# A change to a kernel

A Trainium2 kernel in raw Bass. Each change is traced through the code before it is run; then its result is given, and at the end why.

## The inputs

From the reference program:

~~~python
D_MODEL = 1024
BATCH = 1
SEQ = 1024
DEPTH = 1
N_MIXERS = 2
EPS = 1e-6
ATT_Q_HEADS = 16
ATT_KV_HEADS = 4
ATT_GROUP = ATT_Q_HEADS // ATT_KV_HEADS
ATT_HEAD_DIM = 64
WINDOW = 128
ATT_BLOCK = 128
REL_BUCKETS = 32
REL_MAX_DIST = 128
RET_HEADS = 4
RET_QK_DIM = D_MODEL // RET_HEADS
RET_V_DIM = 2 * RET_QK_DIM
RET_CHUNK = 128
ROPE_BASE = 10000.0
FFN_HIDDEN = -(-8 * D_MODEL // (3 * 256)) * 256
CHUNK = 64
N_MOD = 6
M_HEADS = 4
M_QK_DIM = 128
M_V_DIM = 256
M_QK_WIDTH = M_HEADS * M_QK_DIM
M_V_WIDTH = M_HEADS * M_V_DIM
CONV_WIDTH = 4
A_HEADS = 8
Q_LORA = 384
KV_LORA = 256
QK_NOPE = 128
QK_ROPE = 64
V_HEAD = 128
A_V_WIDTH = A_HEADS * V_HEAD
ROPE_THETA = 10000.0
Q_BLOCK = 128
N_BRANCHES = 2
IN_SIZES = (M_QK_WIDTH, M_QK_WIDTH, M_V_WIDTH, M_V_WIDTH, M_HEADS, M_HEADS,
            Q_LORA, KV_LORA, QK_ROPE, N_BRANCHES * D_MODEL)
D_IN = sum(IN_SIZES)
IN_SPLIT_POINTS = tuple(sum(IN_SIZES[:i + 1]) for i in range(len(IN_SIZES) - 1))
N_GROUPS = 4
def setup_inputs(seed=0):
    out = dict(first_inputs(seed))
    for name, value in second_inputs(seed + 1).items():
        if name != "x":
            out[name + "_2"] = value
    return out
def setup_inputs(seed=0):
    import zlib
    import numpy as np
    out = dict(_drawn_inputs(seed))
    spreads = {}
    factors = {'att_sink': 64.0,
     'mix_norm_pre': 3.931,
     'mix_norm_post': 2.864,
     'ffn_norm_pre': 2.675,
     'ffn_norm_post': 3.423,
     'mod_b_2': 3.458,
     'norm1_g_2': 8.0,
     'conv_b_2': 8.0,
     'igate_b_2': 64.0,
     'fgate_b_2': 7.545,
     'q_norm_g_2': 8.0,
     'kv_norm_g_2': 8.0,
     'w_uq_2': 3.751,
     'norm2_g_2': 5.39,
     'b_group_2': 7.762,
     'b_router_2': 8.0,
     'final_norm_g_2': 7.517}
    for name, (base, spread) in spreads.items():
        noise = np.random.default_rng([zlib.crc32(name.encode()), seed]).standard_normal(out[name].shape)
        drawn = base * np.exp(spread * noise) if base else spread * noise
        out[name] = __import__('jax').numpy.asarray(drawn.astype(out[name].dtype))
    for name, factor in factors.items():
        out[name] = (out[name] * factor).astype(out[name].dtype)
    return out
~~~

## The kernel

This version passes the check below. Parts that the changes do not touch are left out, as marked.

~~~python
from contextlib import ExitStack
import numpy as np
import concourse.bass as bass
from concourse import mybir
F32 = mybir.dt.float32
F32R = mybir.dt.float32r
I32 = mybir.dt.int32
U32 = mybir.dt.uint32
ACT = mybir.ActivationFunctionType
ALU = mybir.AluOpType
AX = mybir.AxisListType
P = 128
D = 1024
KD = D // P
S = 1024
# ... lines 16 to 19 left out
KF = FFN // P
# ... lines 21 to 23 left out
A_AT = X_AT + 32 * KIB
B_AT = A_AT + 64 * KIB
# ... lines 26 to 30 left out
class Chip:
    def __init__(self, nc, ctx):
        self.nc, self.sems = nc, []
        self.psum = ctx.enter_context(nc.psum_tensor("psum", [P, 8, HALF], F32))
        at = C_AT
        self.ones = self.place("ones", [P, P], F32, at)
        self.ident = self.place("ident", [P, P], F32, at + 512)
# ... lines 38 to 41 left out
        self.eps = self.place("eps", [P, 1], F32, at + 2176)
        self.x = self.place("x_res", [P, KD, S], F32, X_AT)
    def place(self, name, shape, dt, at):
        return self.nc.alloc_sbuf_tensor_at(name, shape, dt, offset=at)
    def sem(self, name):
# ... lines 47 to 52 stand in the diff
        self.nc.all_engine_barrier()
    def weights(self, name, kw, raw_at=None):
        at = W_AT if raw_at else W_AT + 8 * kw
        raw = self.place(name + "_w_raw", [P, 2, kw], F32, raw_at or W_AT)
        hi = self.place(name + "_w_hi", [P, 2, kw], F32R, at)
        lo = self.place(name + "_w_lo", [P, 2, kw], F32R, at + 8 * kw)
        return raw, hi, lo
    def weights_in_turns(self, name, kw, raw_at):
        raw = self.place(name + "_w_raw", [P, 2, kw], F32, raw_at)
        both = self.place(name + "_w_split", [P, 2, 2, kw], F32R, W_AT)
        return raw, both[:, :, 0, :], both[:, :, 1, :]
class FirstWeights:
    def __init__(self, chip, name, w_dram, kw, hi, lo, raw=None):
        self.chip, self.w_dram, self.hi, self.lo = chip, w_dram, hi, lo
        self.raw = chip.place(name + "_first_raw", [P, kw], F32, FREE_AT + 5 * KIB)[:] if raw is None else raw
# ... lines 68 to 79 left out
class NextProduct:
    EARLY = 6
    def __init__(self, chip, name, w_dram, w, halves, early=EARLY):
        self.early = early
        self.nc, self.w_dram, self.halves = chip.nc, w_dram, halves
        self.raw, self.hi, self.lo = (t[:, 0, :] for t in w)
        self.arrived, self.hi_made, self.lo_made = (chip.sem(f"{name}_next_{x}") for x in ("arrived", "hi_made", "lo_made"))
    def on_sp(self, sp):
        sp.dma_start(self.raw, self.w_dram[0, :, :]).then_inc(self.arrived, 16)
    def on_act(self, act):
        self.halves.round(range(0, 1))
        act.wait_ge(self.arrived, 16)
        self.nc.scalar.copy(self.hi, self.raw).then_inc(self.hi_made, 1)
        self.halves.round(range(1, self.early))
    def on_pool(self, pool):
        pool.wait_ge(self.hi_made, 1)
        self.nc.gpsimd.tensor_tensor(self.lo, self.raw, self.hi.bitcast(F32), ALU.subtract).then_inc(self.lo_made, 1)
    def on_dve(self, dve):
        self.halves.subtract(dve, range(0, self.early))
class LaterModulation:
    TILES, SPLIT = 8, 5
    def __init__(self, chip, name, w_dram, cond_at, mod_at, places, cols=384, slots=1):
        self.chip, self.w_dram, self.cond_at, self.mod_at, self.COLS, self.slots = chip, w_dram, cond_at, mod_at, cols, slots
# ... lines 103 to 110 left out
    def on_sp(self, sp, j, u):
# ... lines 112 to 125 left out
    def on_dve(self, dve, j, u):
# ... lines 127 to 145 left out
    def turn(self, pe, t, slot):
        pe.wait_ge(self.summed, KD * t + KD + KD * self.slots)
        n = self.COLS // P
        for m in range(n):
            mm = pe.matmul(self.chip.psum[:, 4, ds(n * t + m)], self.acc[slot][:, m * P:(m + 1) * P], self.chip.ones[:, 0:1],
# ... lines 151 to 167 left out
def rstd_steps(chip, name, width, n, bank, summed, out):
# ... lines 169 to 171 left out
    def on_dve(dve):
# ... lines 173 to 175 left out
    def on_act(act):
        act.wait_ge(summed, 1)
        nc.scalar.activation(out[:], sums, ACT.Sqrt, scale=1.0 / width, bias=chip.eps[:, 0:1]).then_inc(root, 1)
    return on_dve, on_act
def norm_modulate(chip, name, xs, n_k, n, load_x=None, update=None, gain=None, scale_col=None, shift_col=None,
# ... lines 181 to 192 left out
    if update:
        y, y_acc, *y_gate = update
# ... lines 195 to 197 left out
    def full(k):
        return whole[:, k, :] if whole is not None else ring[k % 4][:]
# ... lines 200 to 206 left out
    def free_ring(engine, k):
        if whole is None and k >= 4:
            engine.wait_ge(q["hi"], k - 3)
            engine.wait_ge(q["lo"], k - 3)
    with nc.Block() as block:
        @block.sync
        def _(sp):
            if beside:
                beside[0](sp)
            if load_x is not None:
                for u in range(4):
                    sp.dma_start(xs[:, 2 * u:2 * u + 2, :], load_x[:, 2 * u:2 * u + 2, :]).then_inc(x_in[u], 16)
            if store_x is not None:
# ... lines 220 to 222 left out
        def _(pe):
            if update:
                for h in range(nh):
                    mm = nc.tensor.matmul(chip.psum[:, 2 + h, :], chip.ones[:], y_acc[:, h * HALF:(h + 1) * HALF], start=True, stop=True)
                mm.then_inc(y_summed, 1)
            if gain is None:
# ... lines 229 to 231 left out
            for i in range(pairs):
# ... lines 233 to 236 left out
                for h in range(nh):
                    mm = nc.tensor.matmul(chip.psum[:, h, :], chip.ones[:], ring[2 * i % 4][:, h * HALF:(h + 1) * HALF],
# ... lines 239 to 241 left out
        def _(act):
            if update:
                act1(act)
            if gain is None:
                return
            for k in range(n_k):
                if load_x is not None:
                    act.wait_ge(x_in[k // 2], 16)
                if update:
# ... lines 251 to 257 left out
            for k in range(n_k):
                if k % 2 == 0:
                    act.wait_ge(q["t"], k + 1)
                    free_ring(act, k)
                    if scale_col is not None:
# ... lines 263 to 266 left out
                if whole is None:
# ... lines 268 to 270 left out
        def _(dve):
            if gain is not None:
                if scale_col is not None:
# ... lines 274 to 278 left out
            if update:
# ... lines 280 to 295 left out
            if gain is None:
# ... lines 297 to 305 left out
            for k in range(n_k + 2):
                if k < n_k:
# ... lines 308 to 311 left out
                    if k % 2 == 1:
                        dve.wait_ge(q["t"], n_t)
                        free_ring(dve, k)
                        if scale_col is not None:
                            nc.vector.tensor_scalar(full(k), tt[k % 4][:], coef[:, k:k + 1],
                                                    chip.mod[:, shift_col + k:shift_col + k + 1], ALU.mult, ALU.add).then_inc(q["full_d"], 1)
                        else:
# ... lines 319 to 327 stand in the diff
    n_kc = n_k // chunks
    w_raw, w_hi, w_lo = w or chip.weights(name, n_kc * P, raw_at)
    ready = 1 if w else 0
    w_in = [chip.sem(f"{name}_w_in0"), second_in or chip.sem(f"{name}_w_in1")]
    hi_made, lo_made, used = chip.sem(name + "_w_hi_made"), chip.sem(name + "_w_lo_made"), chip.sem(name + "_used")
    first_lo = chip.sem(name + "_first_lo")
    per = 2 * chunks
    two_early = halves is not None and halves.splits
    own_first = two_early and halves.pair
    second_early = halves is not None and halves.between is not None
# ... lines 338 to 340 left out
    tail = chunks * (n_m - 2 * (n_pairs - 1))
    def pairs(engine, body, unroll=False):
        if unroll:
# ... lines 344 to 349 left out
    def tiles(engine, j, steps, work):
        for u in range(steps // chunks):
            work(engine, j, u, sums(u), used, chunks * (2 * j + u + 1) + 2)
    with nc.Block() as block:
        @block.sync
        def _(sp):
# ... lines 356 to 363 left out
            def body(j, is_last, steps):
                for v in range(steps):
                    load(per * j + v, v % 2)
                    if on_sp and v % chunks == chunks - 1:
                        on_sp(sp, j, v // chunks)
            def loaded_body():
                for v in range(2 if second_in else 1, per):
                    load(v, v % 2)
                    if on_sp and v // chunks == 1 and v % chunks == 0:
                        on_sp(sp, 0, 0)
            def body_behind_loaded():
                for v in range(per):
                    load(per + v, v % 2)
                    if on_sp and v == 0:
                        on_sp(sp, 0, 1)
                    if second_sp and v % chunks == chunks - 1:
                        second_sp(sp, v // chunks)
                    if on_sp and v % chunks == chunks - 1:
                        on_sp(sp, 1, v // chunks)
# ... lines 383 to 392 left out
            if following:
                sp.wait_ge(hi_made, per * (n_pairs - 1) + tail + 1)
                sp.wait_ge(lo_made, per * (n_pairs - 1) + tail + 1)
                following.on_sp(sp)
# ... lines 397 to 399 left out
        def _(act):
            def split(slot, s, arrived):
                act.wait_ge(w_in[slot], arrived)
                act.wait_ge(used, s + 1)
                if second_free and isinstance(s, int) and s == 1:
                    second_free(act)
                nc.scalar.copy(w_hi[:, slot, :], w_raw[:, slot, :]).then_inc(hi_made, 1)
            if halves and halves.splits:
                halves.on_act(act, lambda slot=0: split(slot, slot, 16))
            else:
                if not ready:
                    split(0, 0, 16)
                if halves:
                    halves.on_act(act, (lambda: split(1, 1, 16)) if second_early else None)
            if "act" in start:
                start["act"](act)
            def body(j, is_last, steps):
                for v in range(steps):
                    if not (is_last and v == steps - 1) and not ((two_early or second_early) and isinstance(j, int) and j == 0 and v == 0):
                        split((v + 1) % 2, per * j + v + 1, 16 * (chunks * j + (v + 1) // 2 + 1))
                    if on_act and v % chunks == chunks - 1:
                        u = v // chunks
                        on_act(act, j, u, sums(u), used, chunks * (2 * j + u + 1) + 2)
            if second_early and not unroll:
# ... lines 424 to 427 left out
            else:
                pairs(act, body, unroll)
# ... lines 430 to 435 left out
        def _(pool):
            if "pool" in start:
                start["pool"](pool)
            def body(j, is_last, steps, first=False):
                for v in range(steps):
                    if first and v == 0:
# ... lines 442 to 446 left out
                    parts = 4 if chunks > 1 else 1
                    width = n_kc * P // parts
                    for part in range(parts):
                        cols = slice(part * width, (part + 1) * width)
                        last = nc.gpsimd.tensor_tensor(w_lo[:, v % 2, cols], w_raw[:, v % 2, cols], w_hi[:, v % 2, cols].bitcast(F32),
                                                       ALU.subtract)
                    last.then_inc(lo_made, 1)
                    if on_pool and v % chunks == chunks - 1:
                        u = v // chunks
                        on_pool(pool, j, u, sums(u), used, chunks * (2 * j + u + 1) + 2)
            body(0, False, per, first=True)
# ... lines 458 to 460 left out
            if following:
                following.on_pool(pool)
# ... lines 463 to 465 left out
        def _(dve):
# ... lines 467 to 469 left out
            if halves and halves.splits:
                halves.on_dve(dve, split_first)
            else:
                if not ready:
                    split_first()
                if halves:
                    halves.on_dve(dve)
            if "dve" in start:
                start["dve"](dve)
            if on_dve:
                pairs(dve, lambda j, is_last, steps: tiles(dve, j, steps, on_dve), unroll)
# ... lines 481 to 484 left out
                end["dve"](dve)
        @block.tensor
        def _(pe):
            pe.sem_inc(used, 2)
            pe.sem_inc(hi_made, 2 + ready)
# ... lines 490 to 495 stand in the diff
                    pe.wait_ge(lo_made, per * j + v + 3)
                    if c == 0:
                        banks_read(pe, j, u)
                    for k in range(n_kc):
                        for p3, (w, a) in enumerate(((w_hi, hi), (w_hi, lo), (w_lo, hi))):
                            if first:
                                halves.on_pe(pe, u, c * n_kc + k, p3)
                            for h in range(nh):
                                mm = nc.tensor.matmul(chip.psum[:, 2 * u + h, :], w[:, v % 2, k * P:(k + 1) * P],
                                                      (a[u] if isinstance(a, tuple) else a)[:, c * n_kc + k, h * HALF:(h + 1) * HALF],
                                                      start=(c == 0 and k == 0 and p3 == 0),
                                                      stop=(c == chunks - 1 and k == n_kc - 1 and p3 == 2))
                    mm.then_inc(used, 1)
                    if on_pe and c == chunks - 1:
# ... lines 510 to 514 left out
            elif halves and unroll and chunks > 1:
                for j in range(n_pairs):
                    body(j, j == n_pairs - 1, tail if j == n_pairs - 1 else per, first=j == 0)
            elif halves:
                body(0, False, per, first=True)
                with pe.Fori(1, n_pairs - 1) as j:
                    body(j, False, per)
                body(n_pairs - 1, True, tail)
            else:
# ... lines 524 to 533 stand in the diff
    squared, added, copied, coef_made = (chip.sem(f"{name}_{x}") for x in ("squared", "added", "copied", "coef_made"))
    x_in = chip.sem(name + "_x_in")
    def start_sp(sp):
        if beside:
            beside.start_sp(sp)
    def start_pe(pe):
# ... lines 540 to 551 left out
    y_ring = [chip.place(f"{name}_y{u}", [P, n], F32, FREE_AT + (7 + 4 * u) * KIB) for u in range(2)] if spill is not None else None
    y_sent = [chip.sem(f"{name}_y_sent{u}") for u in range(2)]
    def end_act(act):
        if spill is not None:
            for u in range(2):
                act.wait_ge(y_sent[u], 16 * KD // 2)
    def on_pe(pe, j, u):
        if beside:
            beside.on_pe(pe, j, u)
        if other:
            other.on_pe(pe, 2 * j + u)
    def end_sp(sp):
        if load_x is not None:
            sp.dma_start(chip.x[:], load_x).then_inc(x_in, 16)
            sp.wait_ge(x_in, 16)
    def on_act(act, j, u, sums, used, done):
        if gate_col is not None and u == 0 and not (isinstance(j, int) and j > 0):
            act.wait_ge(coef_made, 1)
        if following and 2 * j + u == KD - 1:
            act.wait_ge(used, done - 1)
            following.on_act(act)
# ... lines 573 to 575 left out
        if gate_col is None:
            nc.scalar.copy(tile_of(y, 2 * j + u), sums).then_inc(copied, 1)
        elif spill is None:
            nc.scalar.activation(tile_of(y, 2 * j + u), sums, ACT.Identity, scale=coef[:, ds(2 * j + u)]).then_inc(copied, 1)
        else:
# ... lines 581 to 584 left out
            act.dma_start(spill[2 * j + u, :, :], y_ring[u][:]).then_inc(y_sent[u], 16)
        if other:
            other.on_act(act, 2 * j + u)
    def start_dve(dve):
        if gate_col is not None:
# ... lines 590 to 592 left out
    def on_dve(dve, j, u, sums, used, done):
        if beside:
            beside.on_dve(nc.vector, j, u)
        if following and 2 * j + u == KD - 1:
            following.on_dve(dve)
        dve.wait_ge(squared, 2 * j + u + 1)
        dve.wait_ge(added, 2 * j + u + 1)
        nc.vector.tensor_tensor(acc[:], acc[:], sq[1 - u][:], ALU.add).then_inc(added, 1)
        if other:
            other.on_dve(dve, 2 * j + u)
    gemm(chip, name, w_dram, KD, n_k, hi, lo, n, lambda pe, j, u: pe.wait_ge(copied, 2 * j + u + 1),
# ... lines 604 to 610 stand in the diff
    G_LAST_AT = X_AT + 28 * KIB
    FIRST_ORDER = ("gate_a", "gate_b")
    ORDER = ("sum2", "sum1", "sum3", "sum4", "up_b")
    def __init__(self, chip, w_dram, w_out_dram, w_out, y, y_acc, x_dram, g_dram, m2_dram, s0_dram):
        self.chip, self.nc, self.w_dram, self.y, self.y_acc, self.x_dram = chip, chip.nc, w_dram, y, y_acc, x_dram
# ... lines 616 to 646 left out
        self.w_out = w_out
        self.out_raw = place("fi_out_raw", [P, KF // 2 * P], F32, A_AT + 56 * KIB)
        self.w_out_dram = w_out_dram
# ... lines 650 to 678 left out
    def on_sp(self, sp, early):
# ... lines 680 to 710 left out
        sp.dma_start(self.out_raw[:], self.w_out_dram[0, :, :]).then_inc(q["out_in"], 16)
# ... lines 712 to 729 left out
    def on_pe(self, pe):
        q, chip, mm_ = self.q, self.chip, self.nc.tensor.matmul
# ... lines 732 to 750 left out
        for half in range(2):
            mm_(chip.psum[:, 1 + half, :], chip.ones[:], self.y_acc[:, half * HALF:(half + 1) * HALF], start=True, stop=True)\
                .then_inc(q["y_summed"], 1)
        for k in range(KD):
            pe.wait_ge(q["squared"], k + 1)
            mm_(chip.psum[:, 3, :], chip.ones[:], self.sq[k % 2][:], start=(k == 0), stop=(k == KD - 1)).then_inc(q["used"], 1)
        for j in range(0, KF, 2):
            if j == 6:
                pe.wait_ge(q["added"], KD - 1)
                mm_(chip.psum[:, 5, :], chip.ones[:], self.sq_sum[:], start=True, stop=True).then_inc(q["summed1"], 1)
# ... lines 761 to 789 left out
    def on_act(self, act, early):
        q, nc, chip = self.q, self.nc, self.chip
# ... lines 792 to 898 left out
        for j in range(KF):
# ... lines 900 to 912 left out
            if j == 2:
                act.wait_ge(q["out_in"], 16)
                nc.scalar.copy(self.w_out[1][:, 0, :], self.out_raw[:]).then_inc(q["out_hi"], 1)
    def on_dve(self, dve, early):
        q, v, chip = self.q, self.nc.vector, self.chip
# ... lines 918 to 931 left out
        def update(k, half):
# ... lines 933 to 989 left out
        for k in range(KD):
            update(k, 0)
# ... lines 992 to 1010 left out
        for n in range(2 * KF):
# ... lines 1012 to 1019 left out
            elif n <= 10:
                if n <= 8:
                    update(n - 1, 1)
# ... lines 1023 to 1041 left out
        for j in range(KF):
# ... lines 1043 to 1093 left out
            if j == 2:
                dve.wait_ge(q["out_hi"], 1)
                v.tensor_tensor(self.w_out[2][:, 0, :], self.out_raw[:], self.w_out[1][:, 0, :].bitcast(F32), ALU.subtract)\
# ... lines 1097 to 1102 left out
    def run(self, early, second_in):
        q = self.q
        with self.nc.Block() as block:
            @block.sync
            def _(sp):
                store = self.on_sp(sp, early)
# ... lines 1109 to 1111 left out
                sp.dma_start(self.w_out[0][:, 1, :], self.w_out_dram[1, :, :]).then_inc(second_in, 16)
# ... lines 1113 to 1118 left out
            def _(act):
                self.on_act(act, early)
            @block.vector
            def _(dve):
                self.on_dve(dve, early)
class LoadTiles:
    def __init__(self, tiles, free, until):
        self.tiles, self.free, self.until = tiles, free, until
    def on_act(self, act, m):
        if 1 <= m <= len(self.tiles.tiles):
            self.tiles.load(act, lambda: act.wait_ge(self.free, self.until), (m - 1,))
    def on_dve(self, dve, m):
        pass
    def on_pe(self, pe, m):
        pass
class UpdateAndNorm:
    def __init__(self, chip, acc, y_dram, gain, scale_col, shift_col, x_dram):
        self.chip, self.acc, self.y_dram, self.gain, self.scale_col, self.shift_col, self.x_dram = \
# ... lines 1137 to 1149 left out
    def load_rows(self, sp, part):
# ... lines 1151 to 1153 left out
    def on_act(self, act, m):
# ... lines 1155 to 1171 left out
    def on_dve(self, dve, m):
# ... lines 1173 to 1208 left out
    def on_pe(self, pe, m):
        if m == 0:
            self.chip.nc.tensor.matmul(self.chip.psum[:, 5, :], self.chip.ones[:], self.acc[:], start=True, stop=True)\
                .then_inc(self.y_summed, 1)
        elif m == 5:
            pe.wait_ge(self.added, 7)
            self.chip.nc.tensor.matmul(self.chip.psum[:, 5, :], self.chip.ones[:], self.sum[:], start=True, stop=True)\
                .then_inc(self.summed, 1)
class LastNorm:
# ... lines 1218 to 1222 left out
        self.chip, self.y, self.y_acc, self.gain, self.scale_col, self.shift_col = chip, y, y_acc, gain, scale_col, shift_col
# ... lines 1224 to 1238 left out
    def first_pair(self, pe, w_hi, w_lo, hi, lo, w_lo_made, used):
        chip, mm_ = self.chip, self.chip.nc.tensor.matmul
        def products(u, k, h, start, stop, waits=None):
            for p3, (w, a) in enumerate(((w_hi, hi), (w_hi, lo), (w_lo, hi))):
                if waits is not None and p3 < 2:
# ... lines 1244 to 1254 left out
        mm_(chip.psum[:, 4, :], chip.ones[:], self.y_acc[:], start=True, stop=True).then_inc(self.y_summed, 1)
        early(range(0, 2))
        for k in range(KD):
            pe.wait_ge(self.squared, k + 1)
            mm_(chip.psum[:, 5, :], chip.ones[:], self.sq[k % 4][:], start=(k == 0), stop=(k == KD - 1)).then_inc(self.used, 1)
# ... lines 1260 to 1264 left out
    def on_act(self, act, split):
        chip = self.chip
# ... lines 1267 to 1294 left out
    def on_dve(self, dve, split_first):
        chip, v = self.chip, self.chip.nc.vector
# ... lines 1297 to 1331 left out
SECOND_EARLY = 8
def ffn(chip, w_in_dram, w_out_dram, mod_w_dram, att_y, att_acc, y_dram, x_dram, g_dram, m2_dram, s0_dram):
    w_out = chip.weights_in_turns("ffo", KF // 2 * P, A_AT + 16 * KIB)
# ... lines 1335 to 1337 left out
    gate_up = Sevenths(chip, w_in_dram, w_out_dram, w_out, att_y, att_acc, x_dram, g_dram, m2_dram, s0_dram)
    first = TileHalves(chip, "ff0g", g_dram[0], gate_up.g_sent[0],
                       ((range(0, 3), A_AT + 56 * KIB), (range(3, 7), A_AT), (range(7, 11), A_AT + 8 * KIB), (range(11, 15), X_AT + 16 * KIB),
                        (range(15, 19), A_AT), (range(19, 21), X_AT + 24 * KIB)),
                       g[0][:, :, 0, :], g[0][:, :, 1, :], first=Sevenths.EARLY, between=11,
                       last=(gate_up.g_last, gate_up.q["g0_made"], KF))
    second_in = chip.sem("ff0o_second_in")
    gate_up.run(first, second_in)
    second = TileHalves(chip, "ff1g", g_dram[1], gate_up.g_sent[1],
                        ((range(0, 6), X_AT), (range(6, 11), X_AT + 12 * KIB), (range(11, 16), X_AT + 22 * KIB), (range(16, 22), A_AT)),
                        g[1][:, :, 0, :], g[1][:, :, 1, :], first=SECOND_EARLY, between=SECOND_EARLY + 3)
    def later(half):
        return LaterModulation(chip, f"ff{half}m", mod_w_dram[8 * half:8 * half + 8, :, :], KD, (6 + 3 * half) * KD,
# ... lines 1351 to 1363 stand in the diff
BAND = 3 * P
BIG = -8.0e30
def token_major(chip, pe, a_hi, a_lo, w_hi, w_lo, n_k, width, before, summed, bank=0):
    nc = chip.nc
    for n in range(NB):
# ... lines 1369 to 1384 left out
        self.hi_made, self.lo_made = chip.sem("ba_hi_made"), chip.sem("ba_lo_made")
# ... lines 1386 to 1396 left out
def opening(chip, A, h_hi, h_lo, v, bias, bias_table_dram, weights):
# ... lines 1398 to 1429 left out
    with nc.Block() as block:
# ... lines 1431 to 1464 left out
        def _(pool):
            nc.gpsimd.memset(chip.ones[:], 1.0).then_inc(q["made"], 1)
            nc.gpsimd.memset(chip.eps[:], EPS).then_inc(q["made"], 1)
            nc.gpsimd.memset(chip.ident[:], 0.0).then_inc(q["zeroed"], 1)
            pool.wait_ge(q["zeroed"], 1)
            nc.gpsimd.affine_select(out=chip.ident[:], in_=chip.ident[:], compare_op=ALU.not_equal,
# ... lines 1471 to 1474 left out
        def _(pe):
            pe.wait_ge(q["made"], 3)
            for i in range(KD // 2):
                pe.wait_ge(q["paired"], i + 1)
                for n in range(2):
                    mm = nc.tensor.matmul(chip.psum[:, n, :], chip.ones[:], half(ring[2 * i % 4], n),
# ... lines 1481 to 1499 left out
            for n in range(2):
                mm = nc.tensor.matmul(chip.psum[0:1, n, :], chip.ones[:, 0:1], half(acc[:], n), start=False, stop=True)
            mm.then_inc(q["sh_rows"], 1)
            pe.wait_ge(q["sc_row"], 1)
            for m in range(KD):
                mm = nc.tensor.matmul(chip.psum[:, 5, SC + m:SC + m + 1], sc_row[0:1, m * P:(m + 1) * P], chip.ones[0:1, 0:1],
# ... lines 1506 to 1508 left out
            for m in range(KD):
                mm = nc.tensor.matmul(chip.psum[:, 6, SH + m:SH + m + 1], sh_row[0:1, m * P:(m + 1) * P], chip.ones[0:1, 0:1],
# ... lines 1511 to 1615 left out
def band_attention(chip, weights, sink_dram, h_hi, h_lo, bias, v, y, ahead):
# ... lines 1617 to 1654 left out
    with nc.Block() as block:
# ... lines 1656 to 1755 left out
        def _(pe):
# ... lines 1757 to 1779 left out
            def turn(j):
                nk = band(unit(j)[2])[1]
                for i in range(2):
# ... lines 1783 to 1786 left out
                    for c in range(nk):
                        mm = nc.tensor.transpose(chip.psum[:, TURN + i, c * P:(c + 1) * P],
                                                 pr[u % 6][:, 1 + c * P:1 + (c + 1) * P], chip.ident[:])
# ... lines 1790 to 1813 left out
class Halves:
    splits = False
    def __init__(self, chip, name, y, hi, lo, n_k, slot=0, first=0, between=None):
        self.between = between
        self.nc, self.y, self.hi, self.lo, self.n_k, self.slot, self.first = chip.nc, y, hi, lo, n_k, slot, first
        self.hi_made, self.lo_made = chip.sem(name + "_hi_made"), chip.sem(name + "_lo_made")
# ... lines 1820 to 1827 left out
    def on_act(self, act, second=None):
        if second:
            self.round(range(self.first, self.between))
            second()
            self.round(range(self.between, self.n_k))
        else:
            self.round(range(self.first, self.n_k))
    def on_dve(self, dve):
        self.subtract(dve, range(self.first, self.n_k))
# ... lines 1837 to 1839 left out
class LateHalves(Halves):
    def __init__(self, chip, name, y, hi, lo, n_k, steps, y_made, slot):
        super().__init__(chip, name, y, hi, lo, n_k, slot, between=5)
        self.steps, self.y_made = steps, y_made
    def on_act(self, act, second=None):
        for k in range(self.n_k):
            if k == self.between:
                second()
                act.wait_ge(self.y_made, 4 * XH + 1)
            self.nc.scalar.copy(self.hi[:, k, :], self.y[:, k, :]).then_inc(self.hi_made, 1)
    def on_dve(self, dve):
        for step in self.steps:
            step(dve, XH - 1, 1)
        super().on_dve(dve)
class TileHalves(Halves):
    def __init__(self, chip, name, g_dram, sent, groups, hi, lo, first, between, last=None):
        self.last = last
        super().__init__(chip, name, None, hi, lo, KF, first=first, between=between)
# ... lines 1858 to 1862 left out
    def raw(self, k):
        if self.last and k == KF - 1:
            return self.last[0][:]
# ... lines 1866 to 1874 left out
    def round(self, ks):
        for k in ks:
            if self.last and k == KF - 1:
                self.nc.scalar.wait_ge(self.last[1], self.last[2])
# ... lines 1879 to 1889 left out
def latents(chip, A, h_hi, h_lo, lat, ckv_hi, ckv_lo, key_hi, key_lo, table, sums, weights, halves, kept):
    nc = chip.nc
    KEY, GATES, CQ = KV_K, KV_K + 1, KV_K + 2
    raw_at = B_AT + 40 * KIB
# ... lines 1894 to 1909 left out
    def on_act(act, j, u, sums, used, done):
# ... lines 1911 to 1925 left out
    def on_dve(dve, j, u, sums, used, done):
# ... lines 1927 to 1958 left out
    def on_pe(pe, j, u):
        m = 2 * j + u
        if m == KEY:
            pe.wait_ge(q["paired"], 1)
            for h in range(2):
                mm = nc.tensor.matmul(chip.psum[:, 4 + h, :], chip.ones[:], sq[0][:, h * HALF:(h + 1) * HALF], start=True, stop=True)
# ... lines 1965 to 1970 left out
    gemm(chip, "lat", A["w_lat"], N_LAT, KD, h_hi, h_lo, S, lambda pe, j, u: pe.wait_ge(q["copied"], 2 * j + u + 1),
         on_act=on_act, on_dve=on_dve, on_pe=on_pe, start={"act": start_act},
         raw_at=raw_at, halves=halves, unroll=True)
class KeptRemainder:
# ... lines 1975 to 1978 left out
    def load(self, sp, first, end):
        sp.dma_start(self.tile[:, first:end, :].bitcast(F32), self.dram[:, first:end, :]).then_inc(self.back, 16)
# ... lines 1981 to 1990 left out
        self.w_in, self.hi_made, self.lo_made, self.vw_in, self.vw_hi = \
# ... lines 1992 to 2010 left out
        self.chip, self.w_dram, self.table_dram, self.kept = chip, w_dram, table_dram, kept
# ... lines 2012 to 2022 left out
        self.w_in, self.w_hi, self.w_lo, self.table_in, self.projected, self.made, self.hi_made, self.lo_made = \
# ... lines 2024 to 2089 left out
def latent_attention(chip, weights, queries, cq_raw, cq_sums, cq, ckv, key, y, ahead):
    nc = chip.nc
    WQ, WK = weights.WQ, weights.WK
    w_hi, w_lo, hi_made, lo_made = weights.hi, weights.lo, weights.hi_made, weights.lo_made
# ... lines 2094 to 2131 left out
    with nc.Block() as block:
# ... lines 2133 to 2289 left out
        def _(pe):
# ... lines 2291 to 2323 left out
            def turn(t):
# ... lines 2325 to 2329 left out
                for c in range(t % NB + 1):
                    mm = nc.tensor.transpose(chip.psum[:, TURN + c // 4, (c % 4) * P:(c % 4 + 1) * P],
                                             pr[t % 3][:, c * P:(c + 1) * P], chip.ident[:])
# ... lines 2333 to 2344 left out
            for i in range(2 * NB):
# ... lines 2346 to 2354 left out
                if i == 1:
                    for part in range(2):
                        for n in range(2):
                            mm = nc.tensor.matmul(chip.psum[:, 4 + n, :], chip.ones[:], cq_sums[part][:, n * HALF:(n + 1) * HALF],
# ... lines 2359 to 2385 left out
class GateRows:
    ONE, LI, F, T, B, G, M = range(7)
    def __init__(self, chip, gates, bias_dram, rows_dram, g_cols, first):
        self.chip, self.gates, self.bias_dram, self.rows_dram, self.g_cols = chip, gates, bias_dram, rows_dram, g_cols
        self.first = first
# ... lines 2391 to 2399 left out
    def on_act(self, act, j, u):
# ... lines 2401 to 2419 left out
        elif (j, u) == (7, 0):
            act.wait_ge(self.stored, 48)
            act.dma_start(self.g_blocks[:], self.rows_dram[2, :, :].rearrange("h (n p) -> (h n) p", p=P)).then_inc(self.g_in, 16)
            self.first.on_act(act)
    def on_dve(self, dve, j, u):
# ... lines 2425 to 2443 left out
        elif (j, u) == (7, 0):
            self.first.on_dve(dve)
    def end_sp(self, sp):
        sp.wait_ge(self.stored, 48)
        self.first.on_sp(sp)
    def end_pe(self, pe):
        n = XH * NB
        pe.wait_ge(self.g_in, 16)
        pe.transpose(self.chip.psum[:, 7, 0:n], self.g_blocks[:], self.chip.ident[0:n, 0:n]).then_inc(self.g_turned, 1)
# ... lines 2453 to 2455 left out
class FirstHeadWeights:
# ... lines 2457 to 2463 left out
    def on_sp(self, sp):
        for m in range(2):
            sp.dma_start(self.raw[:, m, :], self.w_dram[m, :, :]).then_inc(self.arrived[m], 16)
    def on_act(self, act):
# ... lines 2468 to 2470 left out
    def on_dve(self, dve):
# ... lines 2472 to 2474 left out
def mlstm(chip, first, part_stored, w_dram, wv_dram, conv_dram, rows_dram, g_cols, h_hi, h_lo, y, sums_dram, ahead):
# ... lines 2476 to 2480 left out
    raw, w_hi, w_lo = first.raw, first.hi, first.lo
# ... lines 2482 to 2494 left out
    later = chip.place("ml_later", [P, P], F32, FREE_AT + 17 * KIB)
# ... lines 2496 to 2508 left out
    def span(c, j):
        first = max(c * HALF, j * P)
        return first - c * HALF, (c + 1) * HALF - first
# ... lines 2512 to 2547 left out
    with nc.Block() as block:
# ... lines 2549 to 2551 left out
            sp.sem_inc(s_["lo_made"], 3)
# ... lines 2553 to 2580 left out
        def _(pool):
            nc.gpsimd.memset(zero[:], 0.0).then_inc(s_["zero_made"], 1)
            nc.gpsimd.memset(later[:], 0.0).then_inc(s_["later_made"], 1)
            pool.wait_ge(s_["later_made"], 1)
            nc.gpsimd.affine_select(out=later[:], in_=later[:], compare_op=ALU.is_ge, fill=1.0e30,
# ... lines 2586 to 2597 left out
            def body(h, more):
# ... lines 2599 to 2605 left out
                nc.gpsimd.tensor_tensor(m_cut[:].rearrange("p (n t) -> p n t", n=NB), m_row[:].rearrange("p (n t) -> p n t", n=NB),
                                        later[:].rearrange("p (o t) -> p o t", o=1).broadcast_to([P, NB, P]),
# ... lines 2608 to 2704 left out
        def _(pe):
            with pe.Fori(0, XH) as h:
# ... lines 2707 to 2728 left out
                for u in range(NU + 1):
# ... lines 2730 to 2736 left out
                    if u >= 1:
# ... lines 2738 to 2745 left out
                        if j == 4 * c + 3:
                            pe.wait_ge(s_["added"], NU * h + x + 1)
                            nc.tensor.matmul(chip.psum[:, 2 + 3 * c + XV, :], chip.ones[:], wsum[:, c, :],
                                             start=True, stop=True).then_inc(s_["totalled"], 1)
    return steps, s_["y_made"]
def merge(chip, name, w_dram, h, branch, out, part_dram, last, halves, beside=None, w=None, following=None):
# ... lines 2752 to 2756 left out
    def on_act(act, j, u, sums, used, done):
        if u == 0:
            act.wait_ge(used, done)
            act.wait_ge(mixed, j + 1)
            if last:
                act.wait_ge(added, j + 1)
            nc.scalar.activation(th[:], sums, ACT.Tanh, scale=0.5).then_inc(th_made, 1)
            if last:
                act.dma_start(part[:], part_dram[ds(j), :, :].rearrange("m p t -> p (m t)")).then_inc(part_in, 16)
            if following and isinstance(j, int) and j == KD - 1:
                following.on_act(act)
        elif not last:
            act.wait_ge(mixed, j + 2)
            act.dma_start(part_dram[ds(j), :, :].rearrange("m p t -> p (m t)"), mix[:, 0, :]).then_inc(stored, 16)
        if beside:
            beside.on_act(act, j, u)
    def on_dve(dve, j, u, sums, used, done):
        if u == 0 and following and isinstance(j, int) and j == KD - 1:
            following.on_dve(dve)
        if u == 1:
            dve.wait_ge(used, done)
            dve.wait_ge(th_made, j + 2)
            if last:
# ... lines 2780 to 2783 left out
            if last:
# ... lines 2785 to 2787 left out
        if beside:
            beside.on_dve(dve, j, u)
# ... lines 2790 to 2801 left out
    def start_sp(sp):
        if last:
# ... lines 2804 to 2806 left out
        if not last:
            sp.sem_inc(stored, 16)
    def end_sp(sp):
        if beside:
            beside.end_sp(sp)
# ... lines 2812 to 2818 stand in the diff
    coef = chip.place("go_coef", [P, KD], F32, FREE_AT)
    acc = chip.place("go_acc", [P, S], F32, FREE_AT + 4 * KIB)
    sq = [chip.place(f"go_sq{u}", [P, S], F32, FREE_AT + (8 + 4 * u) * KIB) for u in range(2)]
    halved, added, squared, summed = (chip.sem("go_" + x) for x in ("halved", "added", "squared", "summed"))
    x_in = [chip.sem(f"go_x_in{u}") for u in range(2)]
    def start_sp(sp):
# ... lines 2825 to 2828 left out
    def on_sp(sp, j, u):
# ... lines 2830 to 2835 left out
    def on_act(act, j, u, sums, used, done):
# ... lines 2837 to 2844 left out
    def on_dve(dve, j, u, sums, used, done):
        dve.wait_ge(used, done)
        dve.wait_ge(x_in[u], 16 * j + 32)
        nc.vector.scalar_tensor_tensor(tile_of(chip.x, 2 * j + u), sums, coef[:, ds(2 * j + u)], tile_of(chip.x, 2 * j + u),
                                       ALU.mult, ALU.add).then_inc(added, 1)
        dve.wait_ge(squared, 2 * j + u + 1)
# ... lines 2851 to 2857 stand in the diff
N_MORE = (TOPK * S - NE) // P
N_BLK = NE + N_MORE
N_OUT = G + NE
FAR = 1000.0
def norm_route(chip, gain, scale_col, shift_col, wr_dram, br_dram, h, h_tm_dram, x_tm, slot_w, more_rows, token_ids,
               xg, raw, squares, gate_col, gate_r, weights, in_blk, of_blk, go_on):
# ... lines 2864 to 2881 left out
    both = chip.place("ro_both", [P, TOPK, NB, NE], F32, FREE_AT + 9 * KIB)
# ... lines 2883 to 2910 left out
    with nc.Block() as block:
# ... lines 2912 to 2953 left out
        def _(pe):
            def turn(t):
# ... lines 2956 to 2958 left out
                for k in range(KD):
                    mm = nc.tensor.transpose(chip.psum[:, 4 + 2 * (t % 2) + k // 4, (k % 4) * P:(k % 4 + 1) * P],
                                             src[:, k, i * P:(i + 1) * P], chip.ident[:])
                mm.then_inc(q["turned"], 1)
            for n in range(2):
                nc.tensor.matmul(chip.psum[:, n, :], chip.ones[:], half(squares[0], n), start=True, stop=False)
                nc.tensor.matmul(chip.psum[:, n, :], chip.ones[:], half(squares[1], n), start=False, stop=True)\
                    .then_inc(q["summed"], 1)
            pe.wait_ge(q["diag_made"], 1)
            for n in range(2):
                mm = nc.tensor.matmul(chip.psum[:, 2 + n, :], chip.ones[:], diag[:, 4 * n:4 * n + 4, :].rearrange("p k t -> p (k t)"),
# ... lines 2970 to 2982 left out
            for i in range(NB):
                mm = nc.tensor.transpose(chip.psum[:, 0, i * N_OUT:(i + 1) * N_OUT], lgt[:, i * P:(i + 1) * P],
                                         chip.ident[0:N_OUT, 0:N_OUT])
# ... lines 2986 to 2993 left out
            nc.tensor.matmul(chip.psum[:, 1, 0:NB * NE], chip.ones[:], o32[:, 3, :, :].rearrange("p t e -> p (t e)"),
                             start=False, stop=True)
            nc.tensor.matmul(chip.psum[:, 2, 0:NE], chip.ones[:], csum[:, :, NB - 1], start=True, stop=True)\
# ... lines 2997 to 3007 left out
        def _(act):
# ... lines 3009 to 3019 left out
            nc.scalar.activation(warm[:], chip.ones[:, 0:1], ACT.Sqrt)
# ... lines 3021 to 3044 left out
        def _(dve):
# ... lines 3046 to 3052 left out
            v.tensor_tensor(diag, chip.ident[:].rearrange("p (o t) -> p o t", o=1).broadcast_to([P, KD, P]),
# ... lines 3054 to 3096 left out
            v.tensor_tensor(o32[:, 3, :, :], csum[:].rearrange("p e t -> p t e"), m, ALU.subtract).then_inc(q["before"], 1)
# ... lines 3098 to 3108 left out
            link(v.tensor_tensor_scan(c32[:, 2, :], chip.ones[:, 0:NE], c32[:, 0, :], 0.0,
# ... lines 3110 to 3156 left out
        for _ in range(2):
# ... lines 3158 to 3196 left out
def experts_programs(chip, raw, xg, h_tm_dram, sums_dram, more_rows, token_ids, slot_w, weights, in_blk, of_blk, combine):
# ... lines 3198 to 3233 left out
    def on_sp(sp, route):
# ... lines 3235 to 3243 left out
        combine.on_sp(sp)
# ... lines 3245 to 3276 left out
    def on_pe(pe, route):
        pe.wait_ge(route["copied"], 2 * NB)
        def turn_x(i):
# ... lines 3280 to 3282 left out
            for k in range(KD):
                mm = nc.tensor.transpose(chip.psum[:, 2 + k // 4, (k % 4) * P:(k % 4 + 1) * P], xg[i % 3][:, k * P:(k + 1) * P],
                                         chip.ident[:])
# ... lines 3286 to 3313 left out
        def turn_a(i):
            pe.wait_ge(q["a_made"], i + 1)
            for n in range(DC):
                mm = nc.tensor.transpose(psum_a(i)[:, n * P:(n + 1) * P], a_tm[:, n * P:(n + 1) * P], chip.ident[:])
# ... lines 3318 to 3335 left out
    def on_act(act):
# ... lines 3337 to 3390 left out
        combine.on_act(act)
    def on_dve(dve, t_stored):
# ... lines 3393 to 3444 left out
        combine.on_dve(dve, psum_o)
    return {"sp": on_sp, "pool": on_pool, "pe": on_pe, "act": on_act, "dve": on_dve}
class Combine:
# ... lines 3448 to 3451 left out
    def __init__(self, chip, x_tm, gate_r, token_ids, sums_dram, final_dram, out_dram):
        self.chip, self.x_tm, self.gate_r, self.sums_dram, self.final_dram, self.out_dram = \
            chip, x_tm, gate_r, sums_dram, final_dram, out_dram
        last = expert_order()[N_BLK - 1]
        self.last_ids = token_ids[:, last:last + 1]
# ... lines 3457 to 3483 left out
    def on_sp(self, sp):
# ... lines 3485 to 3498 left out
    def residual(self, pe, i):
        for s in range(2):
            self.chip.nc.tensor.matmul(self.bank(i, s), self.chip.ident[:], self.x_tm[:, i, s * HALF:(s + 1) * HALF],
# ... lines 3502 to 3508 left out
    def earlier_blocks(self, pe, i):
        for s in range(2):
            mm = self.chip.nc.tensor.matmul(self.bank(i, s), self.chip.ident[:], self.tile(i)[:, s * HALF:(s + 1) * HALF],
# ... lines 3512 to 3540 left out
    def start_act(self, act):
        self.chip.nc.scalar.activation(self.warm[:], self.chip.ones[:, 0:1], ACT.Sqrt)
    def on_act(self, act):
# ... lines 3544 to 3560 left out
    def on_dve(self, dve, psum_o):
# ... lines 3562 to 3593 left out
def two_blocks(nc, A):
    with ExitStack() as ctx:
        chip = Chip(nc, ctx)
        low = 32 * KIB
        bias_rows = nc.dram_tensor("bias_rows", [AH, HALF], F32).ap()
        x_mid = nc.dram_tensor("x_mid", [P, KD, S], F32).ap()
        part = nc.dram_tensor("merged_part", [KD, P, S], F32).ap()
        decay_rows = nc.dram_tensor("decay_rows", [3, XH, S], F32).ap()
        h_tm = nc.dram_tensor("h_token_major", [S, D], F32).ap()
        sums = nc.dram_tensor("expert_sums", [S, D], F32).ap()
# ... lines 3604 to 3636 left out
        last = LastNorm(chip, *ff_last, chip.gains[:, 4, :], 56, 48, h[0], h[1], x_mid)
# ... lines 3638 to 3659 left out
        merge(chip, "gm", A["w_merge_m"], h, branch_s, merged, part, last=True,
              halves=LateHalves(chip, "ml_s", branch, branch_s[0], branch_s[1], KD, steps, y_made, slot=1), w=gm_w,
              following=NextProduct(chip, "go", A["w_out"], go_w, me_s))
# ... lines 3663 to 3681 left out
    def feature_tiles(w, chunks=1):
# ... lines 3683 to 3749 left out
        "w_out": feature_tiles(I["w_out_2"][0]),
# ... lines 3751 to 3769 left out
~~~

## The check

Each version is built for the chip and then run in the instruction-level simulator with its race detector on. The run must end, and the outputs must be finite and agree with the reference within bounds. A version can fail by a data race, a semaphore race, a deadlock, NaN or inf, wrong values, a read of memory that it has not written, or a refusal by the build. The simulator fills memory that was never written with NaN and refuses most reads of bytes that still belong to an earlier tile.

## Change 1, to the kernel above

~~~diff
--- before.py
+++ after.py
@@ -47,6 +47,9 @@
         s = self.nc.alloc_semaphore(name=name)
         self.sems.append(s)
         return s
+    def keep_busy(self, pe, n):
+        for _ in range(n):
+            pe.matmul(self.psum[:, 6, 0:P], self.ones[:], self.ident[:], start=True, stop=True)
     def renew_semaphores(self):
         self.nc.clear_and_free_semaphores(self.sems)
         self.sems = []
@@ -319,9 +322,10 @@
                             nc.vector.tensor_scalar(full(k), tt[k % 4][:], coef[:, k:k + 1], None, ALU.mult).then_inc(q["full_d"], 1)
                 if whole is None and 2 <= k and k - 2 < n_k:
                     make_lo(nc.vector, k - 2)
+FILL = (4, 6)
 def gemm(chip, name, w_dram, n_m, n_k, hi, lo, n, banks_read, on_act=None, on_dve=None, on_pool=None,
          on_sp=None, on_pe=None, start=None, end=None, chunks=1, raw_at=None, halves=None, unroll=False, w=None, ahead=None,
-         following=None, second_sp=None, second_in=None, second_free=None):
+         following=None, second_sp=None, second_in=None, second_free=None, idle=None):
     nc = chip.nc
     start, end = start or {}, end or {}
     nh = n // HALF
@@ -490,6 +494,8 @@
             pe.sem_inc(lo_made, 2 + ready)
             if "pe" in start:
                 start["pe"](pe)
+            if idle:
+                chip.keep_busy(pe, idle[0])
             def body(j, is_last, steps, first=False):
                 for v in range(steps):
                     u, c = v // chunks, v % chunks
@@ -524,10 +530,12 @@
                 pairs(pe, body, unroll)
             if "pe" in end:
                 end["pe"](pe)
+            if idle:
+                chip.keep_busy(pe, idle[1])
 def tile_of(t, i):
     return t[:, ds(i), :].rearrange("p m t -> p (m t)")
 def project(chip, name, w_dram, n_k, hi, lo, n, y, acc, post_gain, gate_col, chunks=1, raw_at=None, load_x=None, beside=None, halves=None,
-            spill=None, other=None, w=None, unroll=False, second_sp=None, second_in=None, second_free=None, following=None):
+            spill=None, other=None, w=None, unroll=False, second_sp=None, second_in=None, second_free=None, following=None, idle=None):
     nc = chip.nc
     sq = [chip.place(f"{name}_sq{u}", [P, n], F32, FREE_AT + (5 + 4 * u) * KIB) for u in range(2)]
     coef = chip.place(name + "_coef", [P, KD], F32, FREE_AT + 13 * KIB + 256)
@@ -604,7 +612,7 @@
          on_act=on_act, on_dve=on_dve, on_sp=beside and beside.on_sp, on_pe=on_pe,
          start={"dve": start_dve, "sp": start_sp, "pe": start_pe},
          end={"sp": end_sp, "dve": end_dve, "pe": end_pe, "act": end_act},
-         second_in=second_in, chunks=chunks, raw_at=raw_at, halves=halves, unroll=unroll or other is not None, w=w, following=following, second_sp=second_sp, second_free=second_free)
+         second_in=second_in, chunks=chunks, raw_at=raw_at, halves=halves, unroll=unroll or other is not None, w=w, following=following, second_sp=second_sp, second_free=second_free, idle=idle)
 class Sevenths:
     EARLY = 7
     G_AT = A_AT + 32 * KIB
@@ -1351,13 +1359,13 @@
                                (B_AT + 56 * KIB, A_AT + 27 * KIB))
     project(chip, "ff0o", w_out_dram, KF, g[0][:, :, 0, :], g[0][:, :, 1, :], HALF, None, acc[0], chip.gains[:, 3, :], 40, chunks=2,
             beside=later(0), spill=y_dram, halves=first, w=w_out, second_in=second_in, unroll=True, second_free=gate_up.g_left,
-            other=LoadTiles(second, first.lo_made, KF), following=NextProduct(chip, "ff1o", w_out_dram, w_out, second, SECOND_EARLY))
+            other=LoadTiles(second, first.lo_made, KF), following=NextProduct(chip, "ff1o", w_out_dram, w_out, second, SECOND_EARLY), idle=FILL)
     update = UpdateAndNorm(chip, acc[0], y_dram, chip.gains[:, 4, :], 56, 48, x_dram)
     def load_rows(sp, part):
         sp.wait_ge(second.lo_made, KF)
         update.load_rows(sp, part)
     project(chip, "ff1o", w_out_dram, KF, g[1][:, :, 0, :], g[1][:, :, 1, :], HALF, y, acc[1], chip.gains[:, 3, :], 40, chunks=2,
-            beside=later(1), other=update, halves=second, w=w_out, unroll=True, second_sp=load_rows)
+            beside=later(1), other=update, halves=second, w=w_out, unroll=True, second_sp=load_rows, idle=FILL)
     return y, acc[1]
 AH, AG, DH = 16, 4, 64
 HPG = AH // AG
@@ -2812,7 +2820,7 @@
     gemm(chip, name, w_dram, 2 * KD, KD, (h[0], branch[0]), (h[1], branch[1]), S,
          lambda pe, j, u: pe.wait_ge((th_made, mixed)[u], j + 1), on_act=on_act, on_dve=on_dve,
          start={"dve": start_dve, "sp": start_sp, "pe": start_pe}, end={"sp": end_sp, "dve": end_dve, "pe": end_pe},
-         halves=halves, unroll=beside is not None, w=w, following=following)
+         halves=halves, unroll=beside is not None, w=w, following=following, idle=FILL if last else (FILL[0], 0))
     return stored
 def gated_output(chip, w_dram, hi, lo, gate_col, load_x, halves, w):
     nc = chip.nc
@@ -2851,7 +2859,7 @@
         dve.wait_ge(summed, 2 * j + u + 1)
         nc.vector.tensor_tensor(acc[:], acc[:], sq[1 - u][:], ALU.add).then_inc(summed, 1)
     gemm(chip, "go", w_dram, KD, KD, hi, lo, S, lambda pe, j, u: pe.wait_ge(added, 2 * j + u + 1),
-         on_act=on_act, on_dve=on_dve, on_sp=on_sp, start={"act": start_act, "dve": start_dve, "sp": start_sp, "pe": start_pe}, halves=halves, w=w)
+         on_act=on_act, on_dve=on_dve, on_sp=on_sp, start={"act": start_act, "dve": start_dve, "sp": start_sp, "pe": start_pe}, halves=halves, w=w, idle=FILL)
     return acc, sq[1]
 G, EPG, TOPK, DE = 4, 8, 2, 256
 NE = G * EPG
~~~

### Trace

1. The hunks in order.
- `keep_busy(pe, n)`: n matmuls into `self.psum[:, 6, 0:P]`, that is bank 6, columns 0 to 127, all partitions. Operands are `ones` and `ident`, with no wait and no increment.
- `FILL = (4, 6)`, and `gemm` gains `idle`.
- gemm's PE stream: `idle[0]` fills after `start["pe"]`, before the first `body`.
- gemm's PE stream: `idle[1]` fills after `end["pe"]`.
- `project` gains `idle` and forwards it.
- ff0o and ff1o pass `FILL`.
- `merge` passes `FILL` when `last`, else `(4, 0)`.
- `gated_output` passes `FILL`.

2. Operand legality. `ones` and `ident` are `[P, P]` F32 in SBUF, so the product is 128 by 128 fp32. It takes 512 bytes per partition of a 2 KiB bank, within the one-bank rule. The same operands occur in passing calls, such as `pe.matmul(self.chip.psum[:, 4, ...], ..., self.chip.ones[:, 0:1]` and the transposes with `chip.ident[:]`. Both are made in `opening` by `nc.gpsimd.memset(chip.ones[:], 1.0)` and the `affine_select`, long before any of these gemms. They sit in the constants area at `C_AT`, placed in `Chip.__init__`. No NaN enters and no form is refused.

3. Semaphore counts. The fills carry no `then_inc`, so `used`, `hi_made`, `lo_made` and the rest keep their values. `pe.sem_inc(used, 2)` still stands ahead of them. No wait changes, so there is no deadlock and no semaphore race from this. They carry no wait either, so nothing orders a fill behind another engine's earlier access except what PE has already waited for.

4. Which banks does gemm itself use? `chip.psum[:, 2 * u + h, :]` with u in 0, 1. For n = S, nh = 2, so banks 0, 1, 2, 3. For n = HALF, nh = 1, so banks 0 and 2. Bank 6 is outside, so a fill's `start=True`, which clears written-bits over its whole bank and the quadrants it touches, spoils no accumulation group of gemm.

5. ff0o and ff1o. The work beside them: `LaterModulation.turn` writes bank 4, `UpdateAndNorm.on_pe` writes bank 5, and `LoadTiles.on_pe` passes. None is bank 6 in the printed lines. Before ff0o runs the Sevenths block, whose printed banks are 1, 2, 3 and 5; its other banks are left out. `second_free=gate_up.g_left` runs on ACT within ff0o and its body is left out. After ff1o, `LastNorm.first_pair` uses banks 4 and 5 in its printed lines. No conflict appears here.

6. gated_output. Its gemm uses banks 0 to 3. DVE reads `sums` there. The trailing six fills of gm and the leading four of go are on one engine and complete in program order, as the Trainium skill's TensorE page says of MATMULs. In norm_route, `chip.psum[:, 4 + 2 * (t % 2) + k // 4, ...]` writes banks 4 to 7 from PE before any reader of those banks, so the trailing fills of an earlier gemm precede it on PE. No suspicion remains there.

7. merge, not last: `(4, 0)` gives four leading fills and an empty loop at the end. `GateRows.end_pe` transposes into bank 7, not 6. No other work of the gates on PE is printed. Nothing is found against bank 6.

8. merge, last, named "gm". This one has `halves=LateHalves(chip, "ml_s", branch, branch_s[0], branch_s[1], KD, steps, y_made, slot=1)`. The class defers work out of mlstm: in `on_dve` it runs `for step in self.steps: step(dve, XH - 1, 1)` inside gm's gemm block. Question: what do those steps read?

9. mlstm's PSUM layout comes from `nc.tensor.matmul(chip.psum[:, 2 + 3 * c + XV, :], chip.ones[:], wsum[:, c, :], ...)`. XV's definition is left out; `M_V_DIM = 256` over `P = 128` gives 2 value tiles per head. For c = 0 the total is in bank 4 and for c = 1 in bank 7. The stride of three banks per c fits two value outputs plus a total: banks 2, 3, 4 for c = 0 and 5, 6, 7 for c = 1. With XV = 2 the highest index is 7, exactly the last of 8 banks.

10. The deferral fits that layout. `step(dve, XH - 1, 1)` is the last head, h = 3, with c = 1. gm's products start in banks 0 to 3, which overlap the c = 0 banks but not 5, 6, 7. So leaving c = 1 unfinished across the block boundary was safe as long as nothing in gm wrote banks 5 to 7. Bank 6 then holds the numerator of value tile 1 for tokens 512 to 1023 of head 3.

11. Are the late steps really what make y? `LateHalves.on_act` waits at k = 5: `act.wait_ge(self.y_made, 4 * XH + 1)`, a threshold of 17, before copying `self.y[:, 5, :]` onward. Tiles 6 and 7 belong to head 3. So y is still being completed by DVE within gm, and the values for it come from the c = 1 accumulators. The bodies of the steps are left out, but the printed bank formula and the split by c point at banks 5 and 6 as the source.

12. Where does PE stand at that moment? In gm's PE stream: `pe.sem_inc(used, 2)`, `pe.sem_inc(hi_made, ...)`, `pe.sem_inc(lo_made, 2 + ready)`, `start["pe"](pe)`, then `chip.keep_busy(pe, 4)`. The waits on halves come only in `body` through `halves.on_pe(...)`, after the fills. The printed PE lines before the fill contain no wait on `y_made` or on DVE; `start_pe` of merge is left out. A block boundary cannot order it either, because the DVE reads lie on the same side of the boundary as the fills.

13. Trip by trip: PE enters gm and issues fill 0 into `psum[:, 6, 0:128]` at once. DVE enters gm and, possibly after its part of the first weights, runs the steps with c = 1, reading bank 6. No semaphore joins the two. The Trainium skill's PSUM page says a TensorE write and a VectorE access of the same bank and quadrant at one time is a collision, whatever the columns. Beyond that, the fill overwrites columns 0 to 127, tokens 512 to 639 of the numerator, with the product of ones and identity, which is all 1.0, so y would be wrong where the fill comes first. Both orders are possible, hence an unordered write against a read.

14. The trailing six fills of gm come after every `halves.on_pe` wait, so the late reads have finished by then. Only the leading four are at fault.

15. Weighing. Operands, semaphores and the other gemms close on the printed lines. The fault met first is gm's four leading fills into bank 6 against the deferred mlstm steps on DVE. The race detector should report it as soon as both accesses have been seen, ahead of any comparison of values. The remaining doubt is the unseen step bodies, `start_pe` of merge and the definition of XV. The forecast is a data race on PSUM bank 6.

Verdict before the run: it fails with a data race (chance of passing: 17 in 100).

### Result

The version failed with a data race.

~~~text
PsumBankConflict: PSUM bank conflict (core 0): DVE READ(psum) and the earlier PE WRITE(psum) both use PSUM bank 6, partitions 0-31, and nothing orders them: the earlier instruction is PE instruction #9330 and engine DVE is only synchronized with PE instructions through #9326.
Prior Instruction I-18990 :  PE Matmult out=[dt.float32@psum_set+3072:[[4096, 128], [1, 128]]] in=[dt.float32@ident_50_set:[[128, 128], [1, 128]], dt.float32@ones_49_set:[[128, 128], [1, 128]]] start_tensor_calc=True stop_tensor_calc=True tile_size=(128, 128) tile_position=(0, 0) 
Current Instruction I-18907 : DVE TensorTensor out=[dt.float32@ml_t1_17365_set+512:[[1024, 128], [1, 512]]] in=[dt.float32@psum_set+3072:[[4096, 128], [1, 512]], dt.float32@ml_rc_17364_set+512:[[1024, 128], [1, 512]]] op=AluOpType.mult  update:S[ml_t_made]++1
~~~

## Trying a fix

Steps 8 to 13 found this fault. The DVE `TensorTensor` read is the deferred c = 1 step; offset 3072 = 6 × 512 is bank 6. PE #9330 is a leading fill of gm, likely the fourth, beyond DVE's #9326. Only gm's leading count has to go.

~~~diff
--- before.py
+++ after.py
@@ -2821,5 +2821,5 @@
          lambda pe, j, u: pe.wait_ge((th_made, mixed)[u], j + 1), on_act=on_act, on_dve=on_dve,
          start={"dve": start_dve, "sp": start_sp, "pe": start_pe}, end={"sp": end_sp, "dve": end_dve, "pe": end_pe},
-         halves=halves, unroll=beside is not None, w=w, following=following, idle=FILL if last else (FILL[0], 0))
+         halves=halves, unroll=beside is not None, w=w, following=following, idle=(0, FILL[1]) if last else (FILL[0], 0))
     return stored
 def gated_output(chip, w_dram, hi, lo, gate_col, load_x, halves, w):
~~~

With `(0, FILL[1])` gm starts without a write to bank 6, so the deferred steps read their sums undisturbed. Its six trailing fills follow products whose halves of `y` need those reads finished. The other gemms keep their fills, and no semaphore count or allocation changes. The remaining risk is a later reader of bank 6 that the first fault hid: gm's trailing fills and those of go have perhaps not been checked yet. A pass is likely. Chance of passing: 90 in 100.

The patched version passed the check.

The patched version passed, which confirms that without gm's four leading fills no unordered write to bank 6 remains that the check finds; it was not run on a chip. The patch cures the fault by removing the conflicting write, and adds no wait. It gives up the fills before gm's first product and keeps its six trailing fills and those of the other gemms. That #9330 is the fourth fill rests partly on the left-out `start_pe`.

## Why change 1 failed

The deciding rule comes from the message and from the Trainium skill's PSUM page: a TensorE write and a VectorE read of one bank and quadrant must be ordered. Before the change these reads were protected because gm's own products use banks 0 to 3, so nothing on PE wrote bank 6 while the deferred steps were open.

A chip could be harmed too, depending on timing (not run). The PSUM page measures a collision as an error with wrong data read, and a fill that lands first replaces columns 0 to 127 with ones.

The trace in hindsight. The verdict before the run was right, and by the real cause. Step 8 decided it by noticing that `LateHalves` carries mlstm work into gm; steps 9 to 13 followed it to bank 6.

Steps 9 to 12 leaned on left-out lines: the value of XV, the bodies of the steps, and merge's `start_pe`. The result settles what mattered: DVE does read bank 6 in a late step, and nothing ahead of the fills orders that read against them. Step 14's clearing of gm's six trailing fills agrees with the patched version, which keeps them and passes. Step 7's clearing of the other merge agrees as well, since its four leading fills remain there. No second fault was named.

To carry over. When filler matmuls are added to a shared gemm routine, check for every caller whether another engine accesses the filler's PSUM bank in the quadrants that the filler writes, work deferred from an earlier block included, and whether a wait orders that access and the filler, one way or the other.
